# A change to a kernel

A Trainium2 kernel in raw Bass. Each change is traced through the code before it is run; then its result is given, and at the end why.

## The inputs

From the reference program:

~~~python
D_MODEL = 1024
BATCH = 1
SEQ = 256
DEPTH = 2
DEC_BATCH = 8
DEC_SEQ = 8
PAST_LEN = 2048
PAGE_SIZE = 128
GLA_HEADS = 4
GLA_DK = D_MODEL // 16
GLA_DV = D_MODEL // 8
GLA_LOWRANK = 16
GLA_TAU = 16.0
RET_HEADS = 4
RET_DK = D_MODEL // 16
RET_DV = D_MODEL // 8
ROPE_BASE = 10000.0
MIX_CHUNK = 32
XA_HEADS = 4
XA_DH = D_MODEL // 8
MEM_LEN = 256
D_FF = ((8 * D_MODEL // 3 + 255) // 256) * 256
CONV_W = 3
NORM_EPS = 1e-6
N_BRANCH = 3
SPLIT_SIZES = (GLA_HEADS * GLA_DK, GLA_HEADS * GLA_DK, GLA_HEADS * GLA_DV, GLA_HEADS * GLA_DV, GLA_LOWRANK,
               RET_HEADS * RET_DK, RET_HEADS * RET_DK, RET_HEADS * RET_DV, RET_HEADS * RET_DV,
               XA_HEADS * XA_DH, N_BRANCH * D_MODEL)
IN_COLS = sum(SPLIT_SIZES)
kernel_name = 'gla_retnet_memxattn_convffn_step'
~~~

The reference program's inputs, by name, type and shape:

~~~text
x_prompt: float32 [1, 256, 1024]
x_sample: float32 [8, 8, 1024]
mem_prompt: float32 [1, 256, 1024]
state_gla: float32 [2, 8, 4, 64, 128]
state_ret: float32 [2, 8, 4, 64, 128]
state_ffn_conv: float32 [2, 8, 2, 2816]
cache_mem_k: float32 [2, 8, 256, 4, 128]
cache_mem_v: float32 [2, 8, 256, 4, 128]
norm1_g: float32 [2, 1024]
w_in: float32 [2, 1024, 6672]
gla_a_up: float32 [2, 16, 256]
gla_a_b: float32 [2, 256]
gla_onorm_g: float32 [2, 512]
ret_gnorm_g: float32 [2, 512]
mem_norm_g: float32 [2, 1024]
w_mem_kv: float32 [2, 1024, 1024]
w_br_gla: float32 [2, 512, 1024]
w_br_ret: float32 [2, 512, 1024]
w_br_xa: float32 [2, 512, 1024]
b_gate: float32 [2, 3072]
w_out: float32 [2, 1024, 1024]
norm2_g: float32 [2, 1024]
w_up: float32 [2, 1024, 5632]
conv_w: float32 [2, 3, 2816]
conv_b: float32 [2, 2816]
w_down: float32 [2, 2816, 1024]
final_g: float32 [1024]
~~~

## The kernel

This version passes the check below. Parts that the changes do not touch are left out, as marked.

~~~python
import math
from contextlib import ExitStack
import concourse.bass as bass
import numpy as np
from concourse import mybir
D_MODEL, SEQ, DEPTH, DEC_BATCH, DEC_SEQ, PAST = 1024, 256, 2, 8, 8, 2048
HEADS, DK, DV, LOWRANK, CHUNK, MEM = 4, 64, 128, 16, 32, 256
D_FF, CONV_W, ROPE_BASE = 2816, 3, 10000.0
P = 128
KT_ = D_MODEL // P
NS = DEC_BATCH * DEC_SEQ
T = SEQ + NS
NCH = SEQ // CHUNK
# ... lines 14 to 16 left out
UW = 8 * P
XSCALE = float(DV) ** -0.5
U_PAR, U_MK, U_MV, U_GA, U_XQ, U_QK, U_GV, U_RV, U_SIL, U_GATE = 0, 1, 5, 9, 10, 14, 22, 26, 30, 38
U_BR, U_OUT, U_UP1, U_DN1, U_UP2, U_DN2, UNITS = 62, 74, 82, 106, 118, 138, 148
C_N1, C_N2, C_MN, C_BG, C_CW, C_CB, C_AB, C_ON, C_GN, C_AU = 0, 8, 16, 24, 48, 114, 136, 138, 142, 146
C_CS = C_AU + 256
NPAR = C_CS + FT * 16
K_ID, K_ONE, K_CEN, K_PERM, K_MASK, K_COS, K_SIN = 0, 128, 256, 384, 512, 832, 1152
K_DQ, K_DK, K_RST, K_DE, K_BM, K_CM, NCON = 1472, 2112, 2752, 3072, 3076, 3084, 3088
def build_trunk(nc, w, x_in, mem_in, cache_k, cache_v, st_in, consts, final_g,
                y_out, pst_out, sst_out, conv_out, mk_out, mv_out):
    f32, f32r, u32 = mybir.dt.float32, mybir.dt.float32r, mybir.dt.uint32
# ... lines 29 to 31 left out
    with ctx:
        def sb(name, shape, dt=f32):
            return ctx.enter_context(nc.sbuf_tensor(name, shape, dt))
        def sem(name):
            return ctx.enter_context(nc.semaphore(name))
        raw = sb("raw", [P, 4, UW])
        whi = sb("whi", [P, 4, UW], f32r)
        wlo = sb("wlo", [P, 2, UW], f32r)
        x = sb("x", [P, KT_, T])
        hh = sb("hh", [P, KT_, T], f32r)
        hl = sb("hl", [P, KT_, T], f32r)
        oh = sb("oh", [P, 12, T], f32r)
        ol = sb("ol", [P, 12, T], f32r)
        par = sb("par", [P, NPAR])
        con = sb("con", [P, NCON])
# ... lines 47 to 57 stand in the diff
            free[0] += n
            assert free[0] <= ARENA, free[0]
            return free[0] - n
        def at(o, *dims):
            n = math.prod(dims)
            v = arena[:, o:o + n]
            if len(dims) == 2:
                v = v.rearrange("p (a b) -> p a b", a=dims[0])
            if len(dims) == 3:
                v = v.rearrange("p (a b c) -> p a b c", a=dims[0], b=dims[1])
            return v
        o_qk = ar(8 * T)
        qd, kd = at(o_qk, 4, T), at(o_qk + 4 * T, 4, T)
        o_v = ar(6 * 512)
        vt = at(o_v, 2, 3, 512)
        memraw = at(o_v, KT_, MEM)
        o_sil = ar(8 * T)
        sil = at(o_sil, 8, T)
        o_ke = ar(4 * T)
        ke = at(o_ke, 4, T)
        o_kt = ar(4 * 3 * P)
        kT = at(o_kt, 4, 3, P)
        o_gn = ar(4 * T)
        o_g = ar(24 * T)
        G = at(o_g, 24, T)
        o_s = ar(4736 + 1024)
        S = at(o_s, NCH, P)
# ... lines 85 to 91 stand in the diff
        pT = at(o_g + 8448, 2, 2, MEM)
        sS = at(o_g + 9472, 512)
        zsb, tmpa, ln1 = at(o_sil, 2, T), at(o_sil + 2 * T, 2, T), at(o_sil + 4 * T, 2, T)
# ... lines 95 to 101 stand in the diff
        AP_ = 258 + 80
        apad = [at(o_g + i * 340, 340) for i in range(2)]
        cc = [[at(o_g + 700 + (3 * i + k) * 340, 340) for k in range(3)] for i in range(2)]
        gg = [at(o_g + 2800 + i * 340, 340) for i in range(2)]
        ff = at(o_g + 3500, 2, T)
        ident, ones, cent, perm = (con[:, k:k + P] for k in (K_ID, K_ONE, K_CEN, K_PERM))
        pb = [ctx.enter_context(nc.psum_tensor(f"bank{i}", [P, 512], f32)) for i in range(8)]
        A, C, B = pb[0:2], pb[2:4], pb[4:8]
        loaded = [sem(f"unit_loaded{i}") for i in range(4)]
        hi_ready, lo_ready, unit_done = sem("hi_ready"), sem("lo_ready"), sem("unit_done")
        x_in_s, con_s, mem_s, fg_s = sem("x_loaded"), sem("consts_loaded"), sem("mem_loaded"), sem("final_g_loaded")
        cache_s = [sem(f"cache_loaded{i}") for i in range(4)]
        st_s = [sem(f"state_loaded{i}") for i in range(2)]
        out_s = {n: sem(f"stored_{n}") for n in ("mk", "mv", "pst", "sst0", "sst1", "conv", "y")}
        sq_ready, sq_used = sem("square_ready"), sem("square_summed")
        rs_ready, hf_ready, hh_ready, hl_ready = sem("rms_ready"), sem("normed_ready"), sem("normed_hi_ready"), sem("normed_lo_ready")
        mf_ready, mh_ready, ml_ready = sem("mem_normed"), sem("mem_hi_ready"), sem("mem_lo_ready")
        evac = sem("scalar_evacuated")
        memv_ready = sem("memv_ready")
        xscore, xmax, xexp, xp_ready = sem("xscores_done"), sem("xmax_ready"), sem("xexp_ready"), sem("xprobs_ready")
        xpt, xpt_ready, xo_done, xoh, xol = sem("xprobs_turned"), sem("xprobsT_ready"), sem("xout_done"), sem("xout_hi"), sem("xout_lo")
        xk_used, xv_used, xst = sem("cache_k_used"), sem("cache_v_used"), sem("sample_scoresT_ready")
        z_done, ln_ready, b_ready, eb_ready = sem("z_done"), sem("ln_ready"), sem("cumsum_ready"), sem("decays_ready")
        rot_done, rot_used, ke_ready, qd_ready = sem("rot_done"), sem("rot_used"), sem("kend_ready"), sem("qdkd_ready")
        v_ready, kt_done, kt_ready, ktm_ready, ktc_ready = (sem(n) for n in ("v_ready", "kendT_done", "kendT_ready", "kendT_of_batches", "kendT_of_chunks"))
        up_done, sc_done, scm_ready, s_ready = sem("chunk_updates_done"), sem("scores_done"), sem("scores_masked"), sem("states_ready")
        o_done, us_done, snew = sem("o_done"), sem("sample_updates_done"), sem("sample_states_new")
        osb_ready, xc_done, gsq_ready, gss_done, gsr_ready = sem("o_copied"), sem("o_centred"), sem("o_squared"), sem("o_square_summed"), sem("o_rms_ready")
        of_ready, ohr, olr = sem("o_final"), sem("o_hi_ready"), sem("o_lo_ready")
        sig_ready, sil_ready = sem("sigmoid_ready"), sem("silu_ready")
        br_used, mg_ready, mgh, mgl = sem("branch_products_used"), sem("merged_ready"), sem("merged_hi"), sem("merged_lo")
        x_ready = sem("x_updated")
# ... lines 134 to 139 stand in the diff
        block = ctx.enter_context(nc.Block())
        @block.sync
        def _(sp):
            sp.dma_start(con[:, :], consts).then_inc(con_s, 16)
# ... lines 144 to 155 left out
        def _(pool):
# ... lines 157 to 161 left out
            with pool.Fori(0, DEPTH) as l:
                pool.wait_ge(hi_ready, l * UNITS + 1)
                pool.sem_inc(lo_ready, 1)
# ... lines 165 to 173 left out
        def _(act):
            l = [0]
            def link(ins):
                act_n[0] += 1
                ins.then_inc(act_c, 1)
                return ins
# ... lines 180 to 210 left out
            with act.Fori(0, DEPTH) as lv:
# ... lines 212 to 249 left out
                def xexp_(e):
# ... lines 251 to 254 left out
                    for a in range(2):
                        i = nc.scalar.activation(pp[:, e % 2, a, :], bank[:, a * MEM:(a + 1) * MEM], ACT.Exp,
                                                 bias=sml[:, 4 * e + 2 + a:4 * e + 3 + a], scale=XSCALE,
# ... lines 258 to 331 left out
                act.wait_ge(xk_used, lv * 8 + 8)
                nc.scalar.activation(sS, C[1][:, :], ACT.Copy).then_inc(xst, 1)
# ... lines 334 to 337 left out
                for u in (U_GV + 2, U_GV + 3):
                    done(u)
                    if u == U_RV - 1:
                        for a in range(3):
                            nc.scalar.activation(vt[:, 0, a, :], B[a][:, :], ACT.Copy).then_inc(v_ready, 1)
                    hi(u + 4)
                xturn(4)
                for u in range(U_RV, U_SIL):
                    done(u)
                    if u == U_SIL - 1:
                        for a in range(3):
                            nc.scalar.activation(vt[:, 1, a, :], B[a][:, :], ACT.Copy).then_inc(v_ready, 1)
# ... lines 350 to 356 left out
                act.wait_ge(xol, lv * 5 + 5)
                for p in range(2):
                    act.dma_start(s0[:, p], st_in[lv, p]).then_inc(st_s[p], 16)
                for p in range(4):
                    act.wait_ge(kt_done, lv * 4 + p + 1)
                    nc.scalar.activation(kT[:, p].rearrange("p a b -> p (a b)"), B[p][:, 0:3 * P], ACT.Copy).then_inc(kt_ready, 1)
                def gated(u):
                    done(u)
                    if u < U_GATE:
                        i = u - U_SIL
                        nc.scalar.activation(sil[:, i, :], A[u % 2][:, 0:T], ACT.Sigmoid).then_inc(sig_ready, 1)
                    else:
                        j = u - U_GATE
                        nc.scalar.activation(G[:, j, :], A[u % 2][:, 0:T], ACT.Sigmoid,
                                             bias=par[:, C_BG + j:C_BG + j + 1]).then_inc(evac, 1)
                    hi(u + 4)
                for p in range(4):
# ... lines 374 to 405 stand in the diff
                        act.wait_ge(out_s[f"sst{p}"], lv * 32 + 16)
                        act.dma_start(s0[:, p], st_in[lv, p + 2]).then_inc(st_s[p], 16)
                for mp in range(4):
                    for b in range(3):
# ... lines 410 to 412 left out
                    for mm in range(2):
                        m = 2 * mp + mm
                        act.wait_ge(mg_ready, lv * 8 + m + 1)
                        nc.scalar.activation(hh[:, m, :], mf[:, m, :], ACT.Copy).then_inc(mgh, 1)
# ... lines 417 to 423 left out
                for j in range(KT_):
                    act.wait_ge(hf_ready, lv * 16 + 8 + j + 1)
                    nc.scalar.activation(hh[:, j, :], hf[:, j, :], ACT.Copy).then_inc(hh_ready, 1)
                def up_pair(j, s, k, banks, u, iv):
# ... lines 428 to 437 left out
                    nc.scalar.activation(cout[:, k, 2:18].rearrange("p (b t) -> p b t", b=8), ps[:, :, 6:8], ACT.Copy).then_inc(a_ready, 1)
                def ups(u0, n, j0, banks):
                    with act.Fori(0, n // 2) as i:
                        for s in range(2):
# ... lines 442 to 449 left out
                            nc.scalar.activation(oh[:, i * 2 + s, :], ff[:, s, :], ACT.Copy).then_inc(fh_ready, 1)
# ... lines 451 to 477 left out
            act.dma_start(y_out, hf).then_inc(out_s["y"], 16)
            act.wait_ge(out_s["y"], 16)
        @block.vector
        def _(dve):
            l = [0]
            V = nc.vector
            def link(ins):
                dve_n[0] += 1
                ins.then_inc(dve_c, 1)
                dve.wait_ge(dve_c, l[0] * DVE_PER + dve_n[0])
            V.memset(zp[:, 0:1], EPS).then_inc(prol, 1)
            V.memset(zp[:, 1:2], GEPS).then_inc(prol, 1)
            dve.wait_ge(rs_ready, 1)
            V.reciprocal(rmem[:, :], rs[:, 0:MEM]).then_inc(prol, 1)
# ... lines 492 to 503 stand in the diff
                        dve.wait_ge(hh_ready, hv + j + 1)
                        V.tensor_tensor(out=hl[:, j, :], in0=hf[:, j, :], in1=hh[:, j, :].bitcast(f32),
                                        op=ALU.subtract).then_inc(hl_ready, 1)
            with dve.Fori(0, DEPTH) as lv:
# ... lines 508 to 510 left out
                for j in range(KT_):
                    V.scalar_tensor_tensor(out=memraw[:, j, :], in0=memraw[:, j, :], scalar=par[:, C_MN + j:C_MN + j + 1],
                                           in1=rmem[:, :], op0=ALU.mult, op1=ALU.mult).then_inc(mf_ready, 1)
# ... lines 514 to 518 left out
                def xmaxes(e):
# ... lines 520 to 523 left out
                    V.tensor_scalar(sml[:, 4 * e + 2:4 * e + 4], sml[:, 4 * e:4 * e + 2], -XSCALE, None, ALU.mult).then_inc(xmax, 1)
# ... lines 525 to 533 left out
                def xlo(e):
# ... lines 535 to 539 left out
                    V.tensor_tensor(out=o, in0=i0, in1=i1.bitcast(f32), op=ALU.subtract).then_inc(xol, 1)
# ... lines 541 to 558 left out
                for p in range(2):
                    dve.wait_ge(eb_ready, lv * 2 + p + 1)
                    dve.wait_ge(evac, lv * EVACS + 13)
                    V.tensor_tensor(out=ke[:, p, :], in0=kd[:, p, :], in1=ee[:, p, :], op=ALU.mult).then_inc(ke_ready, 1)
# ... lines 563 to 566 left out
                    V.scalar_tensor_tensor(out=qd[:, p, :], in0=qd[:, p, :], scalar=float(DK) ** -0.5, in1=eb[:, p, :],
                                           op0=ALU.mult, op1=ALU.mult).then_inc(qd_ready, 1)
# ... lines 569 to 572 left out
                def rope(r):
                    p, buf = 2 + r % 2, kd if r < 2 else qd
                    if r == 3:
                        dve.wait_ge(qd_ready, lv * 4 + 3)
# ... lines 577 to 579 left out
                    V.tensor_tensor(out=rt[:, 0, :], in0=C[0][:, 0:T], in1=con[:, K_SIN:K_SIN + T], op=ALU.mult).then_inc(rot_used, 1)
# ... lines 581 to 584 left out
                    if r >= 2:
                        i.then_inc(qd_ready, 1)
# ... lines 587 to 589 left out
                    V.tensor_scalar(ke[:, p, SEQ:T], kd[:, p, SEQ:T], con[:, K_DE + 2 * (p - 2) + 1:K_DE + 2 * (p - 2) + 2], None,
                                    ALU.mult).then_inc(ke_ready, 1)
# ... lines 592 to 595 left out
                xmaxes(4)
                xnorm(4)
                rope(2)
                rope(3)
# ... lines 600 to 627 stand in the diff
                    for c in range(NCH):
                        upd = B[c // 4][:, (c % 4) * P:(c % 4) * P + P]
                        if p < 2:
                            dec = sml[:, 40 + 8 * p + c:41 + 8 * p + c]
                        else:
                            dec = con[:, K_DE + 2 * (p - 2):K_DE + 2 * (p - 2) + 1]
                        if c == 0:
                            i = V.tensor_copy(S[:, 0, :], upd)
                        else:
                            i = V.scalar_tensor_tensor(out=S[:, c, :], in0=S[:, c - 1, :], scalar=dec, in1=upd, op0=ALU.mult, op1=ALU.add)
                        if c < NCH - 1:
# ... lines 639 to 646 stand in the diff
                        upd = B[2 + b // 4][:, (b % 4) * P:(b % 4) * P + P]
                        dec = zdec[:, p, b:b + 1] if p < 2 else con[:, K_DE + 2 * (p - 2) + 1:K_DE + 2 * (p - 2) + 2]
                        i = V.scalar_tensor_tensor(out=s0[:, p % 2, b, :], in0=s0[:, p % 2, b, :], scalar=dec, in1=upd, op0=ALU.mult, op1=ALU.add)
                        if b < 7:
                            link(i)
# ... lines 652 to 672 stand in the diff
                for mp in range(4):
                    for b in range(3):
                        dve.wait_ge(unit_done, lv * UNITS + U_BR + 3 * mp + b + 1)
                        for mm in range(2):
                            m = 2 * mp + mm
                            V.tensor_tensor(out=(acc if b == 0 else mt)[:, mm, :], in0=BR[b][mm][:, 0:T], in1=G[:, 8 * b + m, :],
                                            op=ALU.mult).then_inc(br_used, 1)
# ... lines 680 to 692 left out
                for m in range(KT_):
                    dve.wait_ge(unit_done, lv * UNITS + U_OUT + m + 1)
                    V.tensor_tensor(out=x[:, m, :], in0=x[:, m, :], in1=A[m % 2][:, 0:T], op=ALU.add).then_inc(x_ready, 1)
# ... lines 696 to 698 left out
                def ups(j0, n, banks, u0):
                    base = dve_n[0]
                    dve.sem_inc(carrier, 1)
                    with dve.Fori(0, n // 2) as i:
# ... lines 703 to 705 left out
                        for s in range(2):
# ... lines 707 to 712 left out
                            V.scalar_tensor_tensor(out=cc[s][2][:, 0:336], in0=apad[s][:, 2:338], scalar=cw(2), in1=cc[s][1][:, 0:336],
                                                   op0=ALU.mult, op1=ALU.add).then_inc(c_ready, 1)
# ... lines 715 to 742 left out
        def _(pe):
            l = [0]
            MM = nc.tensor.matmul
# ... lines 746 to 748 left out
            def three(out, s, c, n, xh, xl, first, last, flip=False):
                wh, wl = whi[:, s % 4, c:c + n], wlo[:, s % 2, c:c + n]
                prods = ((wh, xh), (wh, xl), (wl, xh))
                for i, (a, b) in enumerate(prods):
                    if flip:
                        a, b = b, a
                    r = MM(out, a, b, start=first and i == 0, stop=last and i == 2, skip_group_check=True)
                return r
            def wait_bank(u):
# ... lines 758 to 761 left out
                elif U_XQ <= u < U_GV:
                    pe.wait_ge(evac, l[0] * EVACS + (u - U_GA) + 3)
                elif U_SIL <= u < U_SIL + 2:
                    pe.wait_ge(evac, l[0] * EVACS + 17)
                elif U_SIL + 2 <= u < U_GATE + 2:
                    pe.wait_ge(sil_ready, l[0] * 8 + u - U_SIL - 1)
                elif U_GATE + 2 <= u < U_BR:
                    pe.wait_ge(evac, l[0] * EVACS + 17 + u - U_GATE - 1)
                elif U_OUT <= u < U_OUT + 2:
# ... lines 771 to 790 stand in the diff
                MM(bank[:, 0:width], ones, sq[:, j % 2, 0:width], start=j == 0, stop=j == KT_ - 1).then_inc(sq_used, 1)
            pe.wait_ge(con_s, 16)
            for j in range(KT_):
                sumsq(j, j + 1, B[0], MEM)
            for j in range(KT_):
                sumsq(j, 8 + j + 1, A[0])
            with pe.Fori(0, DEPTH) as lv:
                l[0] = lv
                pe.wait_ge(hi_ready, lv * UNITS + 1)
                pe.sem_inc(unit_done, 1)
# ... lines 801 to 810 left out
                for e in range(4):
                    for a in range(2):
                        r = MM(B[e][:, a * MEM:(a + 1) * MEM], xq[:, e, a * P:(a + 1) * P], memK[:, e, :], start=True, stop=True,
                               skip_group_check=True)
                    r.then_inc(xscore, 1)
                def turn(e):
                    pe.wait_ge(xp_ready, lv * 5 + e + 1)
                    bank = B[e] if e < 4 else C[1]
                    for m in range(2):
                        for a in range(2):
                            r = nc.tensor.transpose(bank[:, m * MEM + a * P:m * MEM + (a + 1) * P], pp[:, e % 2, a, m * P:(m + 1) * P], ident)
                    r.then_inc(xpt, 1)
                def pv(e):
                    pe.wait_ge(xpt_ready, lv * 5 + e + 1)
# ... lines 825 to 849 stand in the diff
                    if r:
                        pe.wait_ge(rot_used, lv * 4 + r)
                    else:
                        pe.wait_ge(b_ready, lv * 2 + 1)
                    MM(C[0][:, 0:T], perm, buf, start=True, stop=True).then_inc(rot_done, 1)
                unit(U_QK, hh, hl, T)
                unit(U_QK + 1, hh, hl, T)
                for p in range(2):
                    MM(C[p][:, 0:T], par[0:LOWRANK, C_AU + p * P:C_AU + (p + 1) * P], tmpa[0:LOWRANK, 0, :], start=True, stop=True).then_inc(z_done, 1)
                unit(U_QK + 2, hh, hl, T)
# ... lines 860 to 885 stand in the diff
                vunit(U_GV, 0, hh, hl, toks, B)
                pe.wait_ge(xst, lv + 1)
                for a in range(2):
                    for m in range(2):
                        r = nc.tensor.transpose(C[1][:, a * MEM + m * P:a * MEM + (m + 1) * P], sS[:, m * 256 + a * P:m * 256 + (a + 1) * P], ident)
                r.then_inc(xscore, 1)
                vunit(U_GV + 1, 1, hh, hl, toks, B)
                vunit(U_GV + 2, 2, hh, hl, toks, B)
                rot(2)
                turn(4)
                vunit(U_GV + 3, 3, hh, hl, toks, B)
# ... lines 897 to 914 stand in the diff
                    pe.wait_ge(ke_ready, lv * 4 + p + 1)
# ... lines 916 to 983 stand in the diff
                BR = [A, C, B]
                pe.wait_ge(evac, lv * EVACS + 41)
                pe.wait_ge(olr, lv * 8 + 8)
# ... lines 987 to 1001 left out
                def ups(u0, n, j0, banks):
                    pe.sem_inc(carrier, 1)
# ... lines 1004 to 1012 left out
                def downs(u0, n, j0, banks, sums):
                    u = u0
                    for q in range(2):
                        for i in range(n // 2):
# ... lines 1017 to 1026 left out
                            if sums and q == 1 and i < 4:
                                if i == 0:
                                    pe.wait_ge(x_ready, lv * 24 + 20)
                                sumsq(i, lv * 16 + 24 + i + 1, A[0])
                pe.wait_ge(hl_ready, lv * 16 + 16)
                AC = [A[0], A[1], C[0], C[1]]
                ups(U_UP1, FA, 0, AC)
                downs(U_DN1, FA, 0, [B, AC], False)
                pe.wait_ge(x_ready, lv * 24 + 12)
                ups(U_UP2, FB, FA, B)
                pe.wait_ge(x_ready, lv * 24 + 16)
                downs(U_DN2, FB, FA, [AC, B], True)
# ... lines 1039 to 1045 stand in the diff
    c[:, K_ID:K_ID + P] = np.eye(P)
    c[:, K_ONE:K_ONE + P] = 1.0
    c[:, K_CEN:K_CEN + P] = np.eye(P) - 1.0 / P
    for m in range(P):
# ... lines 1050 to 1078 left out
def stream(i, a):
# ... lines 1080 to 1082 left out
    at = np.cumsum([0] + sizes)
    col = {n: w_in[:, at[j]:at[j + 1]] for j, n in enumerate(names)}
    par = np.zeros((P, UW), np.float32)
# ... lines 1086 to 1095 left out
    parts = [par[None], tiles(w_mem[:, :512]), rows(w_mem[:, 512:]), tiles(ga), tiles(col["xq"]), tiles(col["gk"]), tiles(col["gq"]),
             tiles(col["rk"]), tiles(col["rq"]), rows(col["gv"]), rows(col["rv"]), tiles(col["gr"]), tiles(col["rg"]), tiles(col["gates"])]
# ... lines 1098 to 1101 left out
    for t0, n in ((0, FA), (FA, FB)):
# ... lines 1103 to 1141 left out
~~~

## The check

Each version is built for the chip and then run in the instruction-level simulator with its race detector on. The run must end, and the outputs must be finite and agree with the reference within bounds. A version can fail by a data race, a semaphore race, a deadlock, NaN or inf, wrong values, a read of memory that it has not written, or a refusal by the build. The simulator fills memory that was never written with NaN and refuses most reads of bytes that still belong to an earlier tile.

## Change 1, to the kernel above

~~~diff
--- before.py
+++ after.py
@@ -47,11 +47,11 @@
         fg = sb("fg", [P, KT_])
         rmem = sb("rmem", [P, MEM])
         rs = sb("rs", [P, T])
-        rstd = sb("rstd", [P, T])
         cout = sb("cout", [P, FT, 18])
         sml = sb("sml", [P, 64])
         zp = sb("zp", [P, 2])
         zdec = sb("zdec", [P, 2, 8])
+        qz = sb("qz", [P, 2, T])
         arena = sb("arena", [P, ARENA])
         free = [0]
         def ar(n):
@@ -85,7 +85,7 @@
         s0 = at(o_s + 1024, 2, 8, P)
         kTm = at(o_s + 3072, 8, P)
         kTc = at(o_s + 4736, NCH, P)
-        scm = at(o_s + 4096, 2, T)
+        scm = at(o_s + 4096, 2 * T)
         memK, memV, xq = at(o_g, 4, MEM), at(o_g + 1024, 2, 512), at(o_g + 2048, 4, T)
         cache = at(o_g + 3328, 4, 1024)
         pp = at(o_g + 7424, 2, 2, MEM)
@@ -95,7 +95,11 @@
         bcum, eb = at(o_sil + 6 * T, 2, T), at(o_gn, 2, T)
         enb, ee = at(o_sil + 2 * T, 2, T), at(o_sil + 4 * T, 2, T)
         rt = at(o_gn + 2 * T, 2, T)
-        osb, gsq, gri, of_ = at(o_gn, 2, T), at(o_gn + 2 * T, 2, T), at(o_ke, 2, T), at(o_ke + 2 * T, 2, T)
+        osb, gsq, gri, of_ = at(o_gn, 2 * T), at(o_gn + 2 * T, 2 * T), at(o_ke, 2 * T), at(o_ke + 2 * T, 2 * T)
+        PART = (slice(0, 2 * SEQ), slice(2 * SEQ, 2 * T))
+        TOK = (slice(0, SEQ), slice(SEQ, T))
+        def heads(v):
+            return v.rearrange("p (e t) -> p e t", e=2)
         sq, hf = at(o_gn, 2, T), at(o_qk, 8, T)
         acc, mt = at(o_ke, 2, T), at(o_kt, 2, T)
         mf = at(o_qk, 8, T)
@@ -134,6 +138,7 @@
         a_ready, c_ready, g_ready, f_ready, fh_ready, fl_ready = (sem(n) for n in ("a_padded", "conv_ready", "gelu_ready", "ff_ready", "ff_hi", "ff_lo"))
         act_c, dve_c = sem("scalar_chain"), sem("vector_chain")
         prol = sem("prologue_done")
+        qz_ready, qz_zero = sem("padded_queries_ready"), sem("queries_padded_with_zeros")
         carrier = sem("wait_carrier")
         ACT_PER, DVE_PER = PER["act"], PER["dve"]
         act_n, dve_n = [0], [0]
@@ -374,32 +379,32 @@
                     u = U_SIL + 8 * p
                     gated(u)
                     gated(u + 1)
-                    gated(u + 2)
-                    gated(u + 3)
                     act.wait_ge(s_ready, lv * 4 + p + 1)
                     act.dma_start(pst_out[lv, p], S[:, NCH - 1, :]).then_inc(out_s["pst"], 16)
+                    gated(u + 2)
+                    if p >= 2:
+                        act.wait_ge(o_done, lv * 4 + p + 1)
+                        for j in range(2):
+                            nc.scalar.activation(osb[:, PART[j]], C[j][:, 0:2 * (SEQ, NS)[j]], ACT.Copy).then_inc(osb_ready, 1)
+                    gated(u + 3)
+                    if p < 2:
+                        act.wait_ge(o_done, lv * 4 + p + 1)
+                    else:
+                        act.wait_ge(xc_done, lv * 2 + p - 1)
+                    for j in range(2):
+                        nc.scalar.activation(gsq[:, PART[j]], C[j][:, 0:2 * (SEQ, NS)[j]], ACT.Square).then_inc(gsq_ready, 1)
+                    gated(u + 4)
                     act.wait_ge(snew, lv * 4 + p + 1)
                     act.dma_start(sst_out[lv, p], s0[:, p % 2]).then_inc(out_s[f"sst{p % 2}"], 16)
-                    if p >= 2:
-                        for e in range(2):
-                            act.wait_ge(o_done, lv * 8 + 2 * p + e + 1)
-                            nc.scalar.activation(osb[:, e, :], C[e][:, 0:T], ACT.Copy).then_inc(osb_ready, 1)
-                    gated(u + 4)
-                    for e in range(2):
-                        if p < 2:
-                            act.wait_ge(o_done, lv * 8 + 2 * p + e + 1)
-                        else:
-                            act.wait_ge(xc_done, lv * 4 + 2 * (p - 2) + e + 1)
-                        nc.scalar.activation(gsq[:, e, :], C[e][:, 0:T], ACT.Square).then_inc(gsq_ready, 1)
+                    act.wait_ge(gss_done, lv * 4 + p + 1)
+                    for j in range(2):
+                        nc.scalar.activation(gri[:, PART[j]], B[2 + j][:, 0:2 * (SEQ, NS)[j]], ACT.Sqrt, scale=1.0 / DV,
+                                             bias=zp[:, 0:1] if p < 2 else zp[:, 1:2]).then_inc(gsr_ready, 1)
                     gated(u + 5)
-                    for e in range(2):
-                        act.wait_ge(gss_done, lv * 8 + 2 * p + e + 1)
-                        nc.scalar.activation(gri[:, e, :], B[2 + e][:, 0:T], ACT.Sqrt, scale=1.0 / DV,
-                                             bias=zp[:, 0:1] if p < 2 else zp[:, 1:2]).then_inc(gsr_ready, 1)
                     gated(u + 6)
-                    for e in range(2):
-                        act.wait_ge(of_ready, lv * 8 + 2 * p + e + 1)
-                        nc.scalar.activation(oh[:, 2 * p + e, :], of_[:, e, :], ACT.Copy).then_inc(ohr, 1)
+                    for j in range(2):
+                        act.wait_ge(of_ready, lv * 8 + 2 * p + j + 1)
+                        nc.scalar.activation(oh[:, 2 * p:2 * p + 2, TOK[j]], heads(of_[:, PART[j]]), ACT.Copy).then_inc(ohr, 1)
                     gated(u + 7)
                     act.wait_ge(out_s["pst"], lv * 64 + p * 16 + 16)
                     if p < 2:
@@ -492,12 +497,14 @@
             dve.wait_ge(prol, 3)
             dve.wait_ge(con_s, 16)
             dve.wait_ge(fg_s, 16)
+            for e in range(2):
+                V.memset(qz[64 - 64 * e:128 - 64 * e, e, :], 0.0).then_inc(qz_zero, 1)
             dve.sem_inc(f_ready, 8)
             def norm(gain, rv, hv, split):
                 dve.wait_ge(rs_ready, rv)
-                link(V.reciprocal(rstd[:, :], rs[:, :]))
+                link(V.reciprocal(rs[:, :], rs[:, :]))
                 for j in range(KT_):
-                    V.scalar_tensor_tensor(out=hf[:, j, :], in0=x[:, j, :], scalar=gain[:, j:j + 1], in1=rstd[:, :],
+                    V.scalar_tensor_tensor(out=hf[:, j, :], in0=x[:, j, :], scalar=gain[:, j:j + 1], in1=rs[:, :],
                                            op0=ALU.mult, op1=ALU.mult).then_inc(hf_ready, 1)
                 if split:
                     for j in range(KT_):
@@ -600,28 +607,26 @@
                 xlo(4)
                 def silu(i):
                     dve.wait_ge(sig_ready, lv * 8 + i + 1)
-                    V.tensor_tensor(out=sil[:, i, :], in0=sil[:, i, :], in1=A[(U_SIL + i) % 2][:, 0:T], op=ALU.mult).then_inc(sil_ready, 1)
-                for e in range(2):
-                    link(V.memset(scm[:, e, :], 0.0))
-                mask = con[:, K_MASK:K_MASK + T].bitcast(u32)
-                for p in range(4):
+                    V.scalar_tensor_tensor(out=sil[:, i, :], in0=sil[:, i, :], scalar=par[:, C_ON + i:C_ON + i + 1],
+                                           in1=A[(U_SIL + i) % 2][:, 0:T], op0=ALU.mult, op1=ALU.mult).then_inc(sil_ready, 1)
+                def pair_operands(p):
+                    dve.wait_ge(qd_ready, lv * 4 + p + 1)
+                    for e in range(2):
+                        V.tensor_copy(qz[64 * e:64 * e + 64, e, :], qd[64 * e:64 * e + 64, p, :]).then_inc(qz_ready, 1)
                     dve.wait_ge(kt_ready, lv * 4 + p + 1)
-                    if p:
-                        dve.wait_ge(us_done, lv * 4 + p)
                     for a in range(2):
-                        i = V.tensor_tensor(out=kTc[:, 4 * a:4 * a + 4, :], in0=kT[:, p, a:a + 1, :].to_broadcast([P, 4, P]),
-                                            in1=con[:, K_CM:K_CM + 4].rearrange("p (b o) -> p b o", o=1).to_broadcast([P, 4, P]), op=ALU.mult)
-                        if a == 0:
-                            link(i)
-                        else:
-                            i.then_inc(ktc_ready, 1)
+                        V.tensor_tensor(out=kTc[:, 4 * a:4 * a + 4, :], in0=kT[:, p, a:a + 1, :].to_broadcast([P, 4, P]),
+                                        in1=con[:, K_CM:K_CM + 4].rearrange("p (b o) -> p b o", o=1).to_broadcast([P, 4, P]),
+                                        op=ALU.mult).then_inc(ktc_ready, 1)
                     V.tensor_tensor(out=kTm[64:128, :, :], in0=kT[64:128, p, 2:3, :].to_broadcast([64, 8, P]),
                                     in1=con[64:128, K_BM:K_BM + 8].rearrange("p (b o) -> p b o", o=1).to_broadcast([64, 8, P]),
                                     op=ALU.mult).then_inc(ktm_ready, 1)
-                    for e in range(2):
-                        dve.wait_ge(sc_done, lv * 8 + 2 * p + e + 1)
-                        dve.sem_inc(carrier, 1)
-                        V.copy_predicated(scm[:, e, :], mask, C[e][:, 0:T]).then_inc(scm_ready, 1)
+                link(V.memset(scm[:, :], 0.0))
+                mask = con[:, K_MASK:K_MASK + T].bitcast(u32)
+                pair_operands(0)
+                for p in range(4):
+                    if p == 0:
+                        silu(0)
                     dve.wait_ge(up_done, lv * 4 + p + 1)
                     if p:
                         dve.wait_ge(out_s["pst"], lv * 64 + p * 16)
@@ -639,8 +644,14 @@
                             link(i)
                         else:
                             i.then_inc(s_ready, 1)
+                    dve.wait_ge(sc_done, lv * 4 + p + 1)
+                    dve.sem_inc(carrier, 1)
+                    for e in range(2):
+                        V.copy_predicated(scm[:, e * SEQ:(e + 1) * SEQ], mask[:, 0:SEQ], C[0][:, e * SEQ:(e + 1) * SEQ]).then_inc(scm_ready, 1)
+                        V.copy_predicated(scm[:, 2 * SEQ + e * NS:2 * SEQ + (e + 1) * NS], mask[:, SEQ:T],
+                                          C[1][:, e * NS:(e + 1) * NS]).then_inc(scm_ready, 1)
                     if p == 0:
-                        for i in range(4):
+                        for i in range(1, 4):
                             silu(i)
                     dve.wait_ge(us_done, lv * 4 + p + 1)
                     for b in range(DEC_BATCH):
@@ -652,21 +663,23 @@
                         else:
                             i.then_inc(snew, 1)
                     if p == 0:
-                        for i in range(4, 7):
-                            silu(i)
+                        silu(4)
+                        silu(5)
+                    if p < 3:
+                        pair_operands(p + 1)
                     if p:
                         dve.wait_ge(olr, lv * 8 + 2 * p)
-                    for e in range(2):
-                        dve.wait_ge(gsr_ready, lv * 8 + 2 * p + e + 1)
-                        link(V.reciprocal(gri[:, e, :], gri[:, e, :]))
-                        g = par[:, (C_ON if p < 2 else C_GN) + (2 * p + e) % 4:(C_ON if p < 2 else C_GN) + (2 * p + e) % 4 + 1]
-                        link(V.scalar_tensor_tensor(out=of_[:, e, :], in0=C[e][:, 0:T], scalar=g, in1=gri[:, e, :], op0=ALU.mult, op1=ALU.mult))
-                        V.tensor_tensor(out=of_[:, e, :], in0=of_[:, e, :], in1=sil[:, 2 * p + e, :], op=ALU.mult).then_inc(of_ready, 1)
-                    if p == 0:
-                        silu(7)
-                    for e in range(2):
-                        dve.wait_ge(ohr, lv * 8 + 2 * p + e + 1)
-                        V.tensor_tensor(out=ol[:, 2 * p + e, :], in0=of_[:, e, :], in1=oh[:, 2 * p + e, :].bitcast(f32),
+                    for j in range(2):
+                        dve.wait_ge(gsr_ready, lv * 8 + 2 * p + j + 1)
+                        link(V.reciprocal(gri[:, PART[j]], gri[:, PART[j]]))
+                        if p == 0:
+                            silu(6 + j)
+                        link(V.tensor_tensor(out=of_[:, PART[j]], in0=C[j][:, 0:2 * (SEQ, NS)[j]], in1=gri[:, PART[j]], op=ALU.mult))
+                        V.tensor_tensor(out=heads(of_[:, PART[j]]), in0=heads(of_[:, PART[j]]), in1=sil[:, 2 * p:2 * p + 2, TOK[j]],
+                                        op=ALU.mult).then_inc(of_ready, 1)
+                    for j in range(2):
+                        dve.wait_ge(ohr, lv * 8 + 2 * p + j + 1)
+                        V.tensor_tensor(out=ol[:, 2 * p:2 * p + 2, TOK[j]], in0=heads(of_[:, PART[j]]), in1=oh[:, 2 * p:2 * p + 2, TOK[j]].bitcast(f32),
                                         op=ALU.subtract).then_inc(olr, 1)
                 dve.wait_ge(evac, lv * EVACS + 41)
                 BR = [A, C, B]
@@ -771,20 +784,30 @@
                     pe.wait_ge(br_used, l[0] * 24 + 24)
                 elif U_OUT + 2 <= u < U_UP1:
                     pe.wait_ge(x_ready, l[0] * 24 + u - U_OUT - 1)
-            def unit(u, xh, xl, n, first_wait=None):
+            def unit(u, xh, xl, n, first_wait=None, small=None):
                 wait_bank(u)
                 ready(u)
                 for k in range(KT_):
                     if first_wait is not None:
                         pe.wait_ge(first_wait[0], first_wait[1] + k + 1)
-                    r = three(A[u % 2][:, 0:n], u, k * P, P, xh[:, k, 0:n], xl[:, k, 0:n], k == 0, k == KT_ - 1)
+                    wh, wl, o = whi[:, u % 4, k * P:(k + 1) * P], wlo[:, u % 2, k * P:(k + 1) * P], A[u % 2][:, 0:n]
+                    for i, (a, b) in enumerate(((wh, xh), (wh, xl), (wl, xh))):
+                        r = MM(o, a, b[:, k, 0:n], start=k == 0 and i == 0, stop=k == KT_ - 1 and i == 2, skip_group_check=True)
+                        if small is not None and k * 3 + i < 23:
+                            small(k * 3 + i)
                 r.then_inc(unit_done, 1)
-            def vunit(u, i, xh, xl, toks, banks):
+            def vunit(u, i, xh, xl, toks, banks, small=None):
                 ready(u)
                 for kk in range(2):
                     k = 2 * i + kk
+                    wh, wl = whi[:, u % 4, kk * 512:(kk + 1) * 512], wlo[:, u % 2, kk * 512:(kk + 1) * 512]
                     for a, t0 in enumerate(toks):
-                        r = three(banks[a][:, :], u, kk * 512, 512, xh[:, k, t0:t0 + P], xl[:, k, t0:t0 + P], k == 0, k == KT_ - 1, True)
+                        for j, (x_, w_) in enumerate(((xh, wh), (xl, wh), (xh, wl))):
+                            r = MM(banks[a][:, :], x_[:, k, t0:t0 + P], w_, start=k == 0 and j == 0, stop=k == KT_ - 1 and j == 2,
+                                   skip_group_check=True)
+                            n = kk * 3 * len(toks) + 3 * a + j
+                            if small is not None and n < 17:
+                                small(n)
                 r.then_inc(unit_done, 1)
             def sumsq(j, n, bank, width=T):
                 pe.wait_ge(sq_ready, n)
@@ -825,25 +848,28 @@
                     for m in range(2):
                         r = MM(B[e][:, 0:SEQ], memV[:, m, e * P:(e + 1) * P], pT[:, e % 2, m, :], start=m == 0, stop=m == 1, skip_group_check=True)
                     r.then_inc(xo_done, 1)
-                def sample_scores(b):
-                    pe.wait_ge(cache_s[b % 4], lv * 64 + 16 * (1 + b // 4))
-                    for h in range(4):
-                        for m in range(2):
-                            o = m * 256 + b * 32 + h * 8
-                            r = MM(C[1][:, o:o + 8], cache[:, b % 4, h * MEM + m * P:h * MEM + (m + 1) * P], xq[:, h, SEQ + 8 * b:SEQ + 8 * b + 8],
-                                   start=True, stop=True, skip_group_check=True)
-                    r.then_inc(xk_used, 1)
-                def sample_values(b):
-                    pe.wait_ge(cache_s[b % 4], lv * 64 + 16 * (3 + b // 4))
-                    for h in range(4):
-                        for m in range(2):
-                            o = h * 64 + b * 8
-                            r = MM(C[1][:, o:o + 8], cache[:, b % 4, m * 512 + h * P:m * 512 + (h + 1) * P],
-                                   pT[:, 0, m, b * 32 + h * 8:b * 32 + h * 8 + 8], start=m == 0, stop=m == 1, skip_group_check=True)
-                    if b < 7:
-                        r.then_inc(xv_used, 1)
-                    else:
-                        r.then_inc(xo_done, 1)
+                def sample_scores(b0, i):
+                    if i >= 16:
+                        return
+                    b, h, m = b0 + i // 8, i // 2 % 4, i % 2
+                    if i % 8 == 0:
+                        pe.wait_ge(cache_s[b % 4], lv * 64 + 16 * (1 + b // 4))
+                    o = m * 256 + b * 32 + h * 8
+                    r = MM(C[1][:, o:o + 8], cache[:, b % 4, h * MEM + m * P:h * MEM + (m + 1) * P], xq[:, h, SEQ + 8 * b:SEQ + 8 * b + 8],
+                           start=True, stop=True, skip_group_check=True)
+                    if i % 8 == 7:
+                        r.then_inc(xk_used, 1)
+                def sample_values(b0, i):
+                    if i >= 16:
+                        return
+                    b, h, m = b0 + i // 8, i // 2 % 4, i % 2
+                    if i % 8 == 0:
+                        pe.wait_ge(cache_s[b % 4], lv * 64 + 16 * (3 + b // 4))
+                    o = h * 64 + b * 8
+                    r = MM(C[1][:, o:o + 8], cache[:, b % 4, m * 512 + h * P:m * 512 + (h + 1) * P],
+                           pT[:, 0, m, b * 32 + h * 8:b * 32 + h * 8 + 8], start=m == 0, stop=m == 1, skip_group_check=True)
+                    if i % 8 == 7:
+                        r.then_inc(xo_done if b == 7 else xv_used, 1)
                 def rot(r):
                     buf = (kd if r < 2 else qd)[:, 2 + r % 2, :]
                     pe.wait_ge(evac, lv * EVACS + 9 + 4 + r + 1)
@@ -860,26 +886,18 @@
                 unit(U_QK + 3, hh, hl, T)
                 turn(0)
                 turn(1)
-                unit(U_QK + 4, hh, hl, T)
                 pe.wait_ge(ln_ready, lv * 2 + 2)
-                sample_scores(0)
-                sample_scores(1)
-                unit(U_QK + 5, hh, hl, T)
+                unit(U_QK + 4, hh, hl, T, small=lambda i: sample_scores(0, i))
+                unit(U_QK + 5, hh, hl, T, small=lambda i: sample_scores(2, i))
                 pv(0)
                 pv(1)
                 turn(2)
                 turn(3)
-                sample_scores(2)
-                sample_scores(3)
-                unit(U_QK + 6, hh, hl, T)
+                unit(U_QK + 6, hh, hl, T, small=lambda i: sample_scores(4, i))
                 rot(0)
-                sample_scores(4)
-                sample_scores(5)
-                unit(U_QK + 7, hh, hl, T)
+                unit(U_QK + 7, hh, hl, T, small=lambda i: sample_scores(6, i))
                 pv(2)
                 pv(3)
-                sample_scores(6)
-                sample_scores(7)
                 rot(1)
                 toks = (0, P, T - P)
                 pe.wait_ge(xol, lv * 5 + 3)
@@ -897,18 +915,8 @@
                 rot(3)
                 pe.wait_ge(xpt_ready, lv * 5 + 5)
                 pe.wait_ge(v_ready, lv * 6 + 3)
-                vunit(U_RV, 0, hh, hl, toks, B)
-                for b in (0, 1):
-                    sample_values(b)
-                vunit(U_RV + 1, 1, hh, hl, toks, B)
-                for b in (2, 3):
-                    sample_values(b)
-                vunit(U_RV + 2, 2, hh, hl, toks, B)
-                for b in (4, 5):
-                    sample_values(b)
-                vunit(U_RV + 3, 3, hh, hl, toks, B)
-                for b in (6, 7):
-                    sample_values(b)
+                for i in range(4):
+                    vunit(U_RV + i, i, hh, hl, toks, B, lambda n: sample_values(2 * i, n))
                 pe.wait_ge(v_ready, lv * 6 + 6)
                 pe.wait_ge(xol, lv * 5 + 4)
                 for p in range(4):
@@ -916,68 +924,78 @@
                     for a, t0 in enumerate(toks):
                         r = nc.tensor.transpose(B[p][:, a * P:(a + 1) * P], ke[:, p, t0:t0 + P], ident)
                     r.then_inc(kt_done, 1)
-                def gated(u):
-                    unit(u, hh, hl, T)
+                def gated(u, small=None):
+                    unit(u, hh, hl, T, small=small)
+                def chunk_update(p, i):
+                    if i >= 2 * NCH:
+                        return
+                    c, e = i // 2, i % 2
+                    h = 2 * (p % 2) + e
+                    r = MM(B[c // 4][64 * e:64 * e + 64, (c % 4) * P:(c % 4) * P + P], kTc[:, c, 64 * e:64 * e + 64],
+                           vt[:, p // 2, c // 4, h * P:(h + 1) * P], start=True, stop=True, skip_group_check=True)
+                    if i == 2 * NCH - 1:
+                        r.then_inc(up_done, 1)
+                def sample_update(p, i):
+                    if i >= 2 * DEC_BATCH:
+                        return
+                    b, e = i // 2, i % 2
+                    h = 2 * (p % 2) + e
+                    r = MM(B[2 + b // 4][64 * e:64 * e + 64, (b % 4) * P:(b % 4) * P + P], kTm[64:128, b, 64 * e:64 * e + 64],
+                           vt[64:128, p // 2, 2, h * P:(h + 1) * P], start=True, stop=True, skip_group_check=True, tile_position=(64, 64 * e))
+                    if i == 2 * DEC_BATCH - 1:
+                        r.then_inc(us_done, 1)
+                def output(p, i):
+                    if i < 6:
+                        e, a = i % 2, i // 2
+                        h = 2 * (p % 2) + e
+                        if a < 2:
+                            o, t0 = C[0][:, e * SEQ + a * P:e * SEQ + (a + 1) * P], e * SEQ + a * P
+                            MM(o, vt[:, p // 2, a, h * P:(h + 1) * P], scm[:, t0:t0 + P], start=i == 0, stop=False, skip_group_check=True)
+                        else:
+                            t0 = 2 * SEQ + e * NS
+                            MM(C[1][:, e * NS:(e + 1) * NS], vt[:, p // 2, 2, h * P:(h + 1) * P], scm[:, t0:t0 + NS], start=e == 0, stop=False,
+                               skip_group_check=True)
+                    elif i < 6 + NCH - 1:
+                        c = i - 5
+                        MM(heads(C[0][:, :])[:, :, c * CHUNK:(c + 1) * CHUNK], S[:, c - 1, :], qz[:, :, c * CHUNK:(c + 1) * CHUNK],
+                           start=False, stop=c == NCH - 1, skip_group_check=True)
+                    elif i < 6 + NCH - 1 + DEC_BATCH:
+                        b = i - 6 - NCH + 1
+                        r = MM(heads(C[1][:, 0:2 * NS])[:, :, 8 * b:8 * b + 8], s0[:, p % 2, b, :], qz[:, :, SEQ + 8 * b:SEQ + 8 * b + 8],
+                               start=False, stop=b == 7, skip_group_check=True)
+                        if b == 7:
+                            r.then_inc(o_done, 1)
+                pe.wait_ge(qz_zero, 2)
+                pe.wait_ge(xol, lv * 5 + 5)
                 for p in range(4):
-                    ty, u = p // 2, U_SIL + 8 * p
+                    u = U_SIL + 8 * p
                     pe.wait_ge(kt_ready, lv * 4 + 4)
-                    pe.wait_ge(qd_ready, lv * 4 + p + 1)
+                    pe.wait_ge(ktc_ready, lv * 8 + 2 * p + 2)
+                    gated(u, lambda i: chunk_update(p, i))
+                    pe.wait_ge(qz_ready, lv * 8 + 2 * p + 2)
                     if p:
                         pe.wait_ge(of_ready, lv * 8 + 2 * p)
-                    else:
-                        pe.wait_ge(xol, lv * 5 + 5)
-                    for e in range(2):
-                        r0 = 64 * e
-                        for a in range(2):
-                            MM(C[e][:, a * P:(a + 1) * P], kd[r0:r0 + 64, p, a * P:(a + 1) * P], qd[r0:r0 + 64, p, a * P:(a + 1) * P],
-                               start=True, stop=True, skip_group_check=True)
-                        MM(C[e][:, SEQ:T], kd[r0:r0 + 64, p, T - P:T], qd[r0:r0 + 64, p, SEQ:T], start=True, stop=True,
-                           skip_group_check=True).then_inc(sc_done, 1)
-                    pe.wait_ge(ktc_ready, lv * 4 + p + 1)
-                    for c in range(NCH):
-                        for e in range(2):
-                            h = 2 * (p % 2) + e
-                            r = MM(B[c // 4][64 * e:64 * e + 64, (c % 4) * P:(c % 4) * P + P], kTc[:, c, 64 * e:64 * e + 64],
-                                   vt[:, ty, c // 4, h * P:(h + 1) * P], start=True, stop=True, skip_group_check=True)
-                    r.then_inc(up_done, 1)
-                    gated(u)
+                    for a in range(2):
+                        MM(heads(C[0][:, :])[:, :, a * P:(a + 1) * P], kd[:, p, a * P:(a + 1) * P], qz[:, :, a * P:(a + 1) * P],
+                           start=True, stop=True, skip_group_check=True)
+                    MM(heads(C[1][:, 0:2 * NS]), kd[:, p, T - P:T], qz[:, :, SEQ:T], start=True, stop=True,
+                       skip_group_check=True).then_inc(sc_done, 1)
                     gated(u + 1)
                     pe.wait_ge(s_ready, lv * 4 + p + 1)
                     pe.wait_ge(st_s[p % 2], lv * 32 + 16 * (1 + p // 2))
-                    for e in range(2):
-                        h, r0 = 2 * (p % 2) + e, 64 * e
-                        pe.wait_ge(scm_ready, lv * 8 + 2 * p + e + 1)
-                        o = C[e]
-                        for a in range(2):
-                            MM(o[:, a * P:(a + 1) * P], vt[:, ty, a, h * P:(h + 1) * P], scm[:, e, a * P:(a + 1) * P], start=a == 0, stop=False,
-                               skip_group_check=True)
-                        MM(o[:, SEQ:T], vt[:, ty, 2, h * P:(h + 1) * P], scm[:, e, SEQ:T], start=False, stop=False, skip_group_check=True)
-                        for c in range(1, NCH):
-                            MM(o[:, c * CHUNK:(c + 1) * CHUNK], S[r0:r0 + 64, c - 1, :], qd[r0:r0 + 64, p, c * CHUNK:(c + 1) * CHUNK],
-                               start=False, stop=False, skip_group_check=True)
-                        for b in range(DEC_BATCH):
-                            r = MM(o[:, SEQ + 8 * b:SEQ + 8 * b + 8], s0[r0:r0 + 64, p % 2, b, :], qd[r0:r0 + 64, p, SEQ + 8 * b:SEQ + 8 * b + 8],
-                                   start=False, stop=b == 7, skip_group_check=True)
-                        r.then_inc(o_done, 1)
+                    pe.wait_ge(scm_ready, lv * 16 + 4 * p + 4)
+                    gated(u + 2, lambda i: output(p, i))
                     pe.wait_ge(ktm_ready, lv * 4 + p + 1)
-                    pe.sem_inc(carrier, 1)
-                    for b in range(DEC_BATCH):
-                        for e in range(2):
-                            h = 2 * (p % 2) + e
-                            r = MM(B[2 + b // 4][64 * e:64 * e + 64, (b % 4) * P:(b % 4) * P + P], kTm[64:128, b, 64 * e:64 * e + 64],
-                                   vt[64:128, ty, 2, h * P:(h + 1) * P], start=True, stop=True, skip_group_check=True, tile_position=(64, 64 * e))
-                    r.then_inc(us_done, 1)
-                    gated(u + 2)
-                    gated(u + 3)
+                    gated(u + 3, lambda i: sample_update(p, i))
                     if p >= 2:
-                        for e in range(2):
-                            pe.wait_ge(osb_ready, lv * 4 + 2 * (p - 2) + e + 1)
-                            MM(C[e][:, 0:T], cent, osb[:, e, :], start=True, stop=True).then_inc(xc_done, 1)
+                        pe.wait_ge(osb_ready, lv * 4 + 2 * (p - 2) + 2)
+                        MM(C[0][:, :], cent, osb[:, PART[0]], start=True, stop=True)
+                        MM(C[1][:, 0:2 * NS], cent, osb[:, PART[1]], start=True, stop=True).then_inc(xc_done, 1)
                     gated(u + 4)
                     pe.wait_ge(snew, lv * 4 + p + 1)
-                    for e in range(2):
-                        pe.wait_ge(gsq_ready, lv * 8 + 2 * p + e + 1)
-                        MM(B[2 + e][:, 0:T], ones, gsq[:, e, :], start=True, stop=True).then_inc(gss_done, 1)
+                    pe.wait_ge(gsq_ready, lv * 8 + 2 * p + 2)
+                    MM(B[2][:, :], ones, gsq[:, PART[0]], start=True, stop=True)
+                    MM(B[3][:, 0:2 * NS], ones, gsq[:, PART[1]], start=True, stop=True).then_inc(gss_done, 1)
                     gated(u + 5)
                     gated(u + 6)
                     gated(u + 7)
@@ -1039,7 +1057,7 @@
                 for m in range(4, KT_):
                     sumsq(m, lv * 16 + 24 + m + 1, A[0])
 EVACS = 41
-PER = {"act": 6, "dve": 195}
+PER = {"act": 6, "dve": 190}
 def constants():
     c = np.zeros((P, NCON), np.float64)
     r = np.arange(P)
~~~

### Trace

1. Hunks in order.
 - Tensors: `rstd` is dropped and `qz` [P, 2, T] added.
 - Views: `scm`, `osb`, `gsq`, `gri`, `of_` become flat 2T; `PART`, `TOK`, `heads` are new.
 - Semaphores: `qz_ready` and `qz_zero` are new.
 - Scalar engine, per pair p: `gated` calls, stores, `osb`, `gsq`, `gri` are reordered and `oh` is rewritten in place, with new counts on `o_done`, `xc_done`, `gss_done`.
 - Vector prologue and `norm`: `qz` memsets; reciprocal of `rs` in place.
 - Vector pair loop: `silu` folds in the gain; `pair_operands` is new; masks and states move; `silu` calls are redistributed.
 - Tensor engine: `unit` and `vunit` take a `small` callback; scores, sample values, chunk updates, outputs and sample updates are interleaved into banks B and C.
 - `PER["dve"]` goes from 195 to 190.

2. Space. In bytes per partition: raw 16384, whi 16384, wlo 8192, x 10240, hh+hl 20480, oh+ol 30720, par 3016 (FT taken as 22), con 12352, fg 32, rmem 1024, rs 1280, cout 1584, sml 256, zp 8, zdec 64, qz 2560. That is 124576. The shown `ar` calls need 2560+3072+2560+1280+1536+1280+7680+5760 = 25728 floats, or 102912 bytes. The total is 227488, against 229376 physical bytes in 224 KiB. `ARENA` itself is left out, so its slack is unknown. Net growth is 1280 bytes, and the printed lines show no overflow.

3. Does the zero padding of `qz` cover every byte read? `V.memset(qz[64 - 64 * e:128 - 64 * e, e, :], 0.0)` writes partitions 64–127 for e=0 and 0–63 for e=1. `V.tensor_copy(qz[64 * e:64 * e + 64, e, :], ...)` writes the other halves. `pe.wait_ge(qz_zero, 2)` and `pe.wait_ge(qz_ready, lv * 8 + 2 * p + 2)` precede the first read, so all bytes exist. For reuse, `pair_operands(p + 1)` runs after `us_done` of p, which a matmul issued after `output(p, ...)` increments. The Trainium skill's TensorE page has matmuls start and complete in program order, so that count also covers the reads of `qz`, `kTc` and `kTm`.

4. Does in-place `rs` lose a value? `link(V.reciprocal(rs[:, :], rs[:, :]))` waits for its own completion before the multiplies. The next write of `rs` belongs to a later norm, whose squares depend on x updates made after these vector reads; the scalar lines that write it are left out.

5. Gain column: `par[:, C_ON + i:C_ON + i + 1]` for i = 0..7 gives 138..145. C_ON holds 138–141 and C_GN 142–145, adjacent, so retention heads still get C_GN.

6. Accumulation flags in C. `output` i=0 has `start=i == 0` on C[0]; i=1..3 find cleared bits and overwrite. i=4 (a=2, e=0) starts C[1]; i=5 overwrites its own columns. Later states add. By the skill's PSUM page the start clears the whole bank's bits, and each bank has only one start in this group, issued first. The A accumulation of the surrounding unit is in another bank.

7. Callback ranges. `unit` calls `small` for indices 0..22; `output` ends at 6+7+8−1 = 20, and the updates at 15. `vunit` calls for 0..16; sample values end at 15. No final increment is dropped.

8. Semaphore totals per layer: `sc_done` 4, `scm_ready` 16, `ktc_ready` 8, `qz_ready` 8, `o_done` 4, `xc_done` 2, `osb_ready` 4, `gsq_ready` 8, `gss_done` 4, `gsr_ready` 8, `of_ready`, `ohr`, `olr` 8. The waits shown use these multipliers, so no threshold is misnumbered.

9. Earlier interleavings: `pe.wait_ge(ln_ready, lv * 2 + 2)` now precedes unit U_QK+4, and cache waits sit inside units. The scalar and DMA lines that feed them are left out, so this cannot be decided here.

10. Pair loop, p=0, lv=0, u=30, traced across three engines. Tensor: unit 30 with chunk updates, scores, unit 31. Vector: `silu(0)` needs sig_ready 1, given by the scalar engine's `gated(30)`. States follow, then `s_ready`, masks, and `silu(1)` to `silu(3)`. Unit 32 needs `sil_ready` 1 and unit 33 needs 2, both available. The scalar engine's `gated(32)` and `gated(33)` give sig_ready 3 and 4. Nothing is stuck.

11. Middle. `us_done` comes from unit 33; vector updates `s0` and gives `snew`, then `silu(4)` needs sig_ready 5. The scalar engine passes `o_done`, squares, and runs `gated(34)`, giving 5. It then waits `snew` (given) and `gss_done` 1, which the tensor engine reaches after unit 34. Sqrt gives gsr_ready 1 and 2; `gated(35)` gives sig_ready 6. `silu(5)` and `pair_operands(1)` proceed. `gated(36)` needs unit 36, whose wait is `sil_ready` 5, met by `silu(4)`. It gives sig_ready 7.

12. End of p=0: can `silu(7)` be reached? Vector, j=0: reciprocal, `silu(6 + j)` = `silu(6)` with sig_ready 7 met, multiplies, of_ready becomes 1. Vector, j=1: gsr_ready 2 is met, reciprocal, then `silu(7)`, which executes `dve.wait_ge(sig_ready, lv * 8 + i + 1)`, that is 8. The multiply that increments of_ready to 2 comes after it in the same queue.

13. Who gives sig_ready 8? Only `gated(u + 7)`, unit 37 < U_GATE = 38. The scalar stream before it reads:
 `gated(u + 6)`
 `for j in range(2): act.wait_ge(of_ready, lv * 8 + 2 * p + j + 1)`
 `gated(u + 7)`
 At j=0 it waits for 1, met. At j=1 it waits for 2. So the scalar engine waits for of_ready 2 before the sigmoid that makes sig_ready 8, and the vector engine waits for sig_ready 8 before the multiply that makes of_ready 2.

14. Can another increment break the cycle? `sig_ready` is incremented only in the `u < U_GATE` branch of `gated`, eight times a layer. `of_ready` is incremented only by the `heads(of_...)` multiply. Both streams block at a wait on their own in-order queue, and the tensor engine can finish unit 37 without helping either. The removed code placed `silu(7)` after both `of_ready` increments, so its scalar waits were met. The cycle is closed in layer 0, on every schedule.

15. Remaining places, briefly. For p ≥ 1 there are no `silu` calls, so the cycle exists only at p=0. B[2] and B[3] reuse is held by `of_ready` and `snew` waits; B[0] and B[1] by `s_ready`.

16. Weighing. The layout, flags, padding and counts shown hold. The undecided places (arena size, cache and `ln_ready` ordering) are only possible faults. The cross wait between `of_ready` 2 and `sig_ready` 8 is certain and stops the first layer before any output is complete. The forecast is a hang.

Verdict before the run: it deadlocks (chance of passing: 3 in 100).

### Result

The version deadlocked.

~~~text
DeadlockException: Deadlock detected!
simulate(): machine quiescent with 20 timeline(s) still parked — deadlock:
  Core 0: ACT waits for DVE, DVE waits for ACT.
  The program has branches, so an instruction said to be still to come may never run.
  Core 0: ACT is stuck at I-817 (Activation, kernel.py:407): o_final (Sem172) is 1 and must be >= 2. DVE I-2331 (TensorTensor, kernel.py:678) adds 1 on each pass of its loop, and DVE is stuck in that loop at I-2338; 7 more instructions would add to it.
  Core 0: DVE is stuck at I-2338 (TensorScalarPtr, kernel.py:610): sigmoid_ready (Sem175) is 7 and must be >= 8. ACT I-746 (Activation, kernel.py:372) adds 1 on each pass of its loop, and ACT is stuck in that loop at I-817; 7 more instructions would add to it.
  Core 0: PL is stuck at I-155 (EventSemaphore, just before kernel.py:1
~~~

## Trying a fix

Steps 12 and 13 found this cycle: the scalar engine's `o_final` (`of_ready`) at 1 of 2 and the vector engine's `sigmoid_ready` (`sig_ready`) at 7 of 8 are its two waits. Only `silu(7)` must move, past both `of_ready` increments; `silu(6)` may stay.

~~~diff
--- before.py
+++ after.py
@@ -673,9 +673,11 @@
                         dve.wait_ge(gsr_ready, lv * 8 + 2 * p + j + 1)
                         link(V.reciprocal(gri[:, PART[j]], gri[:, PART[j]]))
-                        if p == 0:
-                            silu(6 + j)
+                        if p == 0 and j == 0:
+                            silu(6)
                         link(V.tensor_tensor(out=of_[:, PART[j]], in0=C[j][:, 0:2 * (SEQ, NS)[j]], in1=gri[:, PART[j]], op=ALU.mult))
                         V.tensor_tensor(out=heads(of_[:, PART[j]]), in0=heads(of_[:, PART[j]]), in1=sil[:, 2 * p:2 * p + 2, TOK[j]],
                                         op=ALU.mult).then_inc(of_ready, 1)
+                    if p == 0:
+                        silu(7)
                     for j in range(2):
                         dve.wait_ge(ohr, lv * 8 + 2 * p + j + 1)
~~~

`of_ready` reaches 2 before `silu(7)` waits, so the scalar engine can run `gated(u + 7)` and supply count 8. Unit 37 needs only `sil_ready` 6, given by `silu(5)`; unit 39 needs 8 and follows. No linked instruction is added, so `PER` stays 190, and totals and space are unchanged. Later pairs and the second layer were never run, so a race or a wrong value there may still show. The printed waits reveal none, which makes a pass likely. Chance of passing: 88 in 100.

The patched version passed the check.

The run confirms that moving `silu(7)` past both `of_ready` increments ends the deadlock and that both layers pass; the patched version was not run on a chip. The patch cures the fault. It gives up only the place of `silu(7)` between the `j = 1` reciprocal and its multiplies. Moving `gated(u + 7)` ahead of the scalar engine's `of_ready` waits would also open the cycle in the printed lines.

## Why change 1 failed

The deciding rule, from the code and the message: a wait must not precede, in its own queue, an increment that the producer must itself wait for before it gives the awaited count. The previous kernel had the same scalar order, but its `silu(7)` followed both `of_ready` increments.

A chip would hang as well (not run): the Trainium skill's hang guide names unsatisfiable semaphore waits as a cause, and ScalarE and VectorE queues are strict FIFO.

The trace in hindsight. Steps 12 and 13 decided it, and step 14 closed the cycle; all three hold.

Step 9 left the `ln_ready` and cache ordering open because those lines are left out, and step 2 left `ARENA` open. The patched version shares these, so in the simulator neither fails the check. Step 4 also rested partly on unseen writers of `rs`.

Step 8 did not recount `PER["dve"]`. The change drops one `scm` memset link and four `kTc` links, so 195 − 5 = 190 holds. Step 2's 227488 bytes exceed the skill's ≈208 KiB usable on trn2, which takes off 16 KiB of DMA scratch, though not the physical 224 KiB; this kernel builds with `dynamic_dma_scratch_size=1024`, and the build accepted it.

To carry over. When a wait is moved within a queue, list the waits that precede the awaited increment in its producer's queue, follow them through any other engine, and check that none needs an increment issued later in the waiting queue, in every iteration down to the last.
